# A change to a kernel

A Trainium2 kernel in raw Bass for eight cores. Each change is traced through the code before it is run; then its result is given, and at the end why.

## The inputs

From the reference program:

~~~python
D_MODEL = 1024
BATCH = 8
SEQ = 4096
DEPTH = 1
HEAD_DIM = 64
N_ATTN_HEADS = 8
N_GMLP_GROUPS = 8
D_ATTN = N_ATTN_HEADS * HEAD_DIM
D_GMLP = N_GMLP_GROUPS * HEAD_DIM
D_MIX = D_ATTN + D_GMLP
D_IN = 3 * D_ATTN + 2 * D_GMLP
DILATIONS = ((128, 1), (512, 4), (2048, 16))
ROPE_THETA = 500000.0
ROPE_DIM = HEAD_DIM // 4
CHUNK = 128
D_FF = 2816
CONV_WIDTH = 3
D_PLE = 256
LN_EPS = 1e-5
ALPHA = (2.0 * DEPTH) ** 0.25
BETA = (8.0 * DEPTH) ** -0.25
NEG_INF = -1e30
def setup_inputs(seed: int = 0) -> dict:
    key = jax.random.key(seed)
    ks = jax.random.split(key, 24)
    nrm = lambda k, shape, scale: jax.random.normal(k, shape, dtype=jnp.float32) * scale
    gain = lambda k, n: 1.0 + nrm(k, (DEPTH, n), 0.01)
    bias = lambda k, n: nrm(k, (DEPTH, n), 0.01)
    x = nrm(ks[0], (BATCH, SEQ, D_MODEL), 1.0)
    p = nrm(ks[1], (DEPTH, BATCH, SEQ, D_PLE), 1.0)
    offs = jax.random.randint(ks[2], (BATCH, 1), 0, 1024, dtype=jnp.int32)
    positions = offs + jnp.arange(SEQ, dtype=jnp.int32)[None, :]
    w_in = nrm(ks[3], (DEPTH, D_MODEL, D_IN), D_MODEL ** -0.5)
    col_scale = jnp.concatenate([jnp.ones((2 * D_ATTN,), jnp.float32),
                                 jnp.full((D_ATTN,), BETA, jnp.float32),
                                 jnp.ones((2 * D_GMLP,), jnp.float32)])
    w_in = w_in * col_scale
    return {
        "x": x,
        "p": p,
        "positions": positions,
        "w_in": w_in,
        "ln_z_g": gain(ks[4], D_GMLP),
        "ln_z_b": bias(ks[5], D_GMLP),
        "w_s": nrm(ks[6], (DEPTH, N_GMLP_GROUPS, CHUNK, CHUNK), CHUNK ** -0.5),
        "b_s": 1.0 + nrm(ks[7], (DEPTH, N_GMLP_GROUPS, CHUNK), 0.01),
        "w_o": nrm(ks[8], (DEPTH, D_MIX, D_MODEL), BETA * D_MIX ** -0.5),
        "ln1_g": gain(ks[9], D_MODEL),
        "ln1_b": bias(ks[10], D_MODEL),
        "w_ff_a": nrm(ks[11], (DEPTH, D_MODEL, D_FF), BETA * D_MODEL ** -0.5),
        "w_ff_b": nrm(ks[12], (DEPTH, D_MODEL, D_FF), BETA * D_MODEL ** -0.5),
        "conv_w": nrm(ks[13], (DEPTH, CONV_WIDTH, D_FF), CONV_WIDTH ** -0.5),
        "conv_b": bias(ks[14], D_FF),
        "w_ff_down": nrm(ks[15], (DEPTH, D_FF, D_MODEL), BETA * D_FF ** -0.5),
        "ln2_g": gain(ks[16], D_MODEL),
        "ln2_b": bias(ks[17], D_MODEL),
        "w_ple_gate": nrm(ks[18], (DEPTH, D_MODEL, D_MODEL), D_MODEL ** -0.5),
        "b_ple_gate": bias(ks[19], D_MODEL),
        "w_ple_in": nrm(ks[20], (DEPTH, D_PLE, D_MODEL), BETA * D_PLE ** -0.5),
        "ln3_g": gain(ks[21], D_MODEL),
        "ln3_b": bias(ks[22], D_MODEL),
    }
~~~

## The kernel

This version passes the check below. Parts that the changes do not touch are left out, as marked.

~~~python
import numpy as np
import concourse.bass as bass
import concourse.mybir as mybir
from concourse.bass_utils import run_bass_kernel_spmd
F32 = mybir.dt.float32
BF16 = mybir.dt.bfloat16
I32 = mybir.dt.int32
AF = mybir.ActivationFunctionType
ALU = mybir.AluOpType
S = 4096
D = 1024
DFF = 2816
NF = 22
DPLE = 256
ALPHA = float(2.0 ** 0.25)
EPS = 1e-5
PI = float(np.pi)
TWO_PI = float(2 * np.pi)
C1 = 6.28125
C2 = TWO_PI - C1
KB = 1024
NT = 8
NPT = 5
NR = 10
NCHUNK = 84
NW = 8
NACC = 64
class Tick:
    def __init__(self, nc, name):
        self.sem = nc.alloc_semaphore(name)
        self.n = 0
    def up(self, ins):
        ins.then_inc(self.sem, 1)
        self.n += 1
        return self.n
def attention_tiles():
    out = []
    for n16 in range(2):
        def tok(n, r):
            return slice(2048 * n + r, 2048 * (n + 1), 16)
        for u in range(n16 + 1):
            for j in range(4):
                out.append(dict(d=16, u=u, j=j, n16=n16,
                                blk=[(tok(n16 - u, 4 * j + i), tok(n16, 4 * j + i), None, None) for i in range(4)]))
        for w in range(4 * n16, 4 * n16 + 4):
            for u in range(2):
                blk = []
                for b in range(4):
                    n = 4 * w + b
                    if n >= u:
                        blk.append((slice(128 * (n - u), 128 * (n - u + 1)), slice(128 * n, 128 * (n + 1)), n - u,
                                    slice(128 * b, 128 * (b + 1))))
                out.append(dict(d=1, u=u, w=w, n16=n16, blk=blk))
            for u in range(2 if w else 1):
                blk = []
                for r in range(4):
                    blk.append((slice(512 * (w - u) + r, 512 * (w - u + 1), 4), slice(512 * w + r, 512 * (w + 1), 4),
                                4 * (w - u) + r, slice(r, 512, 4)))
                out.append(dict(d=4, u=u, w=w, n16=n16, blk=blk))
            out[-1]["last"] = True
    return out
def build():
    nc = bass.Bass("TRN2", target_bir_lowering=False)
    def din(name, shape, dt=F32):
        return nc.dram_tensor(name, list(shape), dt, kind="ExternalInput").ap()
# ... lines 66 to 78 left out
    LNP = ("ln1_g", "ln1_b", "ln2_g", "ln2_b", "ln3_g", "ln3_b", "b_ple_gate")
# ... lines 80 to 87 left out
    out_d = nc.dram_tensor("out", [S, D], F32, kind="ExternalOutput").ap()
    tape = nc.dram_tensor("tape", [NCHUNK, 128, D], BF16).ap()
    vscr = nc.dram_tensor("vscr", [S, 512], BF16).ap()
    rope_scr = nc.dram_tensor("rope_scr", [3, 8, S], F32).ap()
    def sb(name, shape, dt, off):
        assert off % 32 == 0, (name, off)
        return nc.alloc_sbuf_tensor_at(name, list(shape), dt, offset=int(off))
    ps = nc.alloc_psum_tensor("ps", [128, 8, 512], F32)
    psb = ps.bitcast(BF16)
    CC = sb("CC", [128, 8, S], BF16, 16 * KB)
# ... lines 98 to 101 left out
    lnst = sb("lnst", [128, 4, 2, 6], F32, c0 + 1312)
    zmv = sb("zmv", [128, 4, 4], F32, c0 + 1312 + 192)
    nhalf = sb("nhalf", [128, 1], F32, c0 + 1600)
    mvr = sb("mvr", [128, 3, 4, 4], F32, c0 + 1632)
    KT = sb("KT", [128, 4, S], BF16, 82 * KB)
    XT = [sb("XT%d" % i, [128, 8, 512], BF16, 114 * KB + 8 * KB * i) for i in range(3)]
# ... lines 108 to 116 left out
    TC = sb("TC", [128, 512], F32, 191 * KB)
    TS = sb("TS", [128, 512], F32, 193 * KB)
# ... lines 119 to 129 left out
    VB = [{d: sb("VB%d_%d" % (d, i), [128, 97, 64], BF16, 114 * KB + 37248 * i + 12416 * k)
           for k, d in enumerate((1, 4, 16))} for i in range(2)]
    PT16 = sb("PT16", [128, 2, 32, 128], BF16, 187 * KB)
    PT = [sb("PT%d" % i, [128, 2, 4, 128], BF16, 203 * KB + 2 * KB * i) for i in range(NPT)]
    rc = [sb("rc%d" % i, [128, 512], F32, 213 * KB + 2 * KB * i) for i in range(2)]
    t0 = 82 * KB
    lnp = {nm: sb("lnp_" + nm, [128, D], F32, t0 + 4 * KB * i) for i, nm in enumerate(LNP)}
    gtmp = [sb("gtmp0", [128, D], F32, 110 * KB), sb("gtmp1", [128, D], F32, 219 * KB + 128)]
    x1s = [sb("x1_0", [128, 4, D], F32, 114 * KB), sb("x1_1", [128, 4, D], F32, 151 * KB)]
    wog = [sb("wog%d" % i, [128, D], BF16, 130 * KB + 2 * KB * i) for i in range(8)]
    wple = [sb("wple%d" % i, [128, D], BF16, 146 * KB + 2 * KB * i) for i in range(2)]
    gT = sb("gT", [128, NF, 512], BF16, 167 * KB)
    pT = sb("pT_sb", [128, 2, 512], BF16, 189 * KB)
    ring = [sb("ring%d" % i, [128, D], BF16, 191 * KB + 2 * KB * i) for i in range(NR)]
    abuf = [sb("abuf%d" % i, [128, 520], F32, 211 * KB + 2080 * i) for i in range(2)]
    cacc = [sb("cacc%d" % i, [128, 512], F32, 215 * KB + 128 + 2 * KB * i) for i in range(2)]
    cw = sb("cw", [128, 3 * NF], F32, 223 * KB + 256)
    cb = sb("cb", [128, NF], F32, 223 * KB + 256 + 288)
    halo = sb("halo", [128, NF, 2], F32, 223 * KB + 256 + 384)
    G = attention_tiles()
    NG = len(G)
    def sem(name):
        return nc.alloc_semaphore(name)
    s_idf, s_masks, s_invf, s_perm = (sem(n) for n in ("idf_in", "masks_in", "invf_in", "perm_in"))
    s_wsf, s_lz = sem("wsf_in"), sem("z_params_in")
    s_pos, s_rr, s_sin = (sem(n) for n in ("pos_in", "rr_made", "sin_done"))
    s_rsc, s_tab = sem("rope_out"), sem("rope_in")
# ... lines 157 to 166 left out
    s_ones = sem("vb_ones")
    s_vb = [[sem("vb_in%d_%d" % (i, j)) for j in range(4)] for i in range(2)]
    s_sc, s_exp, s_mk, s_pv = (sem(n) for n in ("scored", "exped", "masked", "pv_done"))
    s_acc, s_rc, s_norm, s_d16 = (sem(n) for n in ("acc_done", "recip_done", "attn_done", "d16_used"))
    s_lnp, s_bpl = sem("lnp_in"), sem("bpl_in")
    s_cw, s_cb, s_halo0 = (sem(n) for n in ("cw_in", "cb_in", "halo_zero"))
    s_ring = [sem("ring_in%d" % i) for i in range(NR)]
    s_wog = [sem("wog_in%d" % i) for i in range(8)]
    s_wple = [sem("wple_in%d" % i) for i in range(2)]
    s_x = [[sem("x_in%d_%d" % (i, tt)) for tt in range(4)] for i in range(2)]
    s_pT = sem("pT_in")
    s_wo, s_x1a = sem("wo_done"), sem("x1_added")
    s_mv = [sem("ln%d_meanvar" % i) for i in (1, 2, 3)]
    s_rs = [sem("ln%d_rstd" % i) for i in (1, 2, 3)]
    s_aff = [sem("ln%d_done" % i) for i in (1, 2, 3)]
    s_tr1, s_tr2, s_ct1, s_ct2 = (sem(n) for n in ("x1_transposed", "x2_transposed", "x1T_copied", "x2T_copied"))
    s_a, s_b, s_ab, s_cc, s_c2, s_gl, s_gt = (sem(n) for n in (
        "a_done", "b_done", "a_copied", "conv_tap2", "conv_taps", "gelu_done", "gated"))
    s_dn, s_wd, s_x2 = (sem(n) for n in ("down_done", "down_chunk_used", "x2_added"))
    s_gp, s_pl, s_gb, s_th, s_gm, s_x3 = (sem(n) for n in (
        "gate_done", "ple_done", "gate_biased", "gate_tanh", "gate_times", "x3_added"))
    s_out = [sem("out%d" % tt) for tt in range(4)]
    PROJ = []
    for t8 in (0, 1):
        PROJ += [("u", t8, c) for c in range(4)] + [("z", t8, c) for c in range(4)] + [("v", t8, c) for c in range(4)]
# ... lines 192 to 194 left out
    PLACE = {key: i for i, key in enumerate(PROJ)}
    def p_tile(q):
        g = G[q % NG]
        if g["d"] == 16:
            b = 16 * g["u"] + 4 * g["j"]
            return PT16[:, :, b:b + 4, :]
        return PT[PTN[q] % NPT][:, :, 0:len(g["blk"]), :]
    PTN, PVN, WIN = {}, {}, {}
    for q in range(4 * NG):
        g = G[q % NG]
        if g["d"] != 16:
            PTN[q] = len(PTN)
            if "last" in g:
                WIN[q] = len(WIN)
            else:
                PVN[q] = len(PVN)
    PTQ = {n: q for q, n in PTN.items()}
    TR2 = (0, 1, 3, 5)
    GATE = (2, 4, 7, 10)
    PLE = (3, 5, 8, 11)
    WO = (13, 14, 16, 17)
    TR1 = (16, 17, 19, 20)
    NCU = 88
    def down_bank(tt):
        return 4 + 2 * tt if tt < 2 else 2 * tt - 4
    def ln_wait(eng, ln, w, tt):
        eng.wait_ge(s_aff[ln], 4 * w + tt + 1)
    def wo_round(w):
        return 0 if w <= 1 else 2 * (w - 1)
    def gate_round(w):
        return 2 * min(w, NW - 2) + 1
    def ring_wait(pe, m):
        pe.wait_ge(s_ring[m % NR], 16 * (m // NR + 1))
    def pe_program(pe):
        def project(key):
# ... lines 230 to 259 left out
        def rope_project(t8, j):
            pe.wait_ge(s_wqk[j], 16)
            pe.wait_ge(s_xT[t8 % 3], 16 * (t8 // 3 + 1))
            if t8:
                pe.wait_ge(s_rr1, 2 * (t8 - 1) + j + 1)
            for kc in range(8):
                ins = pe.matmul(ps[:, j, :], lhsT=wqk[j][:, 128 * kc:128 * (kc + 1)], rhs=XT[t8 % 3][:, kc, :],
                                start=(kc == 0), stop=(kc == 7))
            ins.then_inc(s_rp, 1)
        def spatial(i):
            if i == 0:
                pe.wait_ge(s_wsm, 1)
            pe.wait_ge(s_zn, i + 1)
            if i >= 2:
                pe.wait_ge(s_cg, i - 1)
            for gp in range(4):
                for hf in range(2):
                    g = 2 * gp + hf
                    ins = pe.matmul(ps[64 * hf:64 * (hf + 1), 6 + i % 2, 128 * gp:128 * (gp + 1)],
                                    lhsT=zn[i % 2][:, 64 * g:64 * (g + 1)], rhs=wsm[:, g, :], start=True, stop=True)
            ins.then_inc(s_sp, 1)
# ... lines 281 to 308 left out
        def qk(q):
            g = G[q % NG]
            hp = q // NG
            if q >= 2:
                pe.wait_ge(s_exp, q - 1)
            for i, b in enumerate(g["blk"]):
                for hh in range(2):
                    po = 64 * hh
                    ins = pe.matmul(ps[:, 2 * (q % 2) + hh, 128 * i:128 * (i + 1)], lhsT=KT[po:po + 64, hp, b[0]],
                                    rhs=CC[po:po + 64, hp, b[1]], start=True, stop=True)
            ins.then_inc(s_sc, 1)
        def values(hp, d, blk, hh):
            t = VB[hp % 2][d]
            i = 3 * blk if hh else 3 * blk + 2
            return t[:, i:i + 2, :].rearrange("p a b -> p (a b)")
        def vb_wait(hp, w):
            if w % 4 < 2:
                pe.wait_ge(s_vb[hp % 2][w // 4 * 2 + w % 4], 16 * 3 * (hp // 2 + 1))
# ... lines 327 to 359 left out
        LA = 2
# ... lines 361 to 366 left out
        def wo(w, tt, bank):
            i = 4 * w + tt
            for hf in range(2):
                for k in range(8):
                    if hf == 0:
                        pe.wait_ge(s_wog[k], 16 * (wo_round(w) + 1))
                    ins = pe.matmul(ps[:, bank + hf, :], lhsT=CC[:, k, 128 * i:128 * (i + 1)],
                                    rhs=wog[k][:, 512 * hf:512 * (hf + 1)], start=(k == 0), stop=(k == 7))
            ins.then_inc(s_wo, 1)
        def transposes(w, tt, ln, bank):
            ln_wait(pe, ln, w, tt)
            for k in range(8):
                ins = pe.transpose(out=ps[:, bank + k // 4, (k % 4) * 128:(k % 4 + 1) * 128],
                                   in_=x1s[w % 2][:, tt, 128 * k:128 * (k + 1)], identity=identf[:])
            ins.then_inc(s_tr1 if ln == 0 else s_tr2, 1)
        def gate(w, tt, bank):
            i = 4 * w + tt
            pe.wait_ge(s_ct2, i + 1)
            for hf in range(2):
                for k in range(8):
                    if hf == 0:
                        pe.wait_ge(s_wog[k], 16 * (gate_round(w) + 1))
                    ins = pe.matmul(ps[:, bank + hf, :], lhsT=CC[:, k, 128 * i:128 * (i + 1)],
                                    rhs=wog[k][:, 512 * hf:512 * (hf + 1)], start=(k == 0), stop=(k == 7))
            ins.then_inc(s_gp, 1)
        def ple(w, tt, bank):
            pe.wait_ge(s_pT, 16 * (w + 1))
            for hf in range(2):
                for k in range(2):
                    ins = pe.matmul(ps[:, bank + hf, :], lhsT=pT[:, k, 128 * tt:128 * (tt + 1)],
                                    rhs=wple[k][:, 512 * hf:512 * (hf + 1)], start=(k == 0), stop=(k == 1))
            ins.then_inc(s_pl, 1)
        def up(w, f, half):
            n = NF * w + f
            m = NCU * w + 2 * f + half
            ring_wait(pe, m)
            if f >= 2:
                if half == 0:
                    pe.wait_ge(s_cc, n - 1)
                else:
                    pe.wait_ge(s_gt, n - 1)
            elif w:
                pe.wait_ge(s_x2, 4 * (w - 1) + half + 3)
            for kc in range(8):
                ins = pe.matmul(ps[:, 2 * half + f % 2, :], lhsT=ring[m % NR][:, 128 * kc:128 * (kc + 1)],
                                rhs=CC[:, kc, 512 * w:512 * (w + 1)], start=(kc == 0), stop=(kc == 7))
            ins.then_inc(s_a if half == 0 else s_b, 1)
        def down(w, f, pair):
            ring_wait(pe, NCU * w + 44 + NF * pair + f)
            pe.wait_ge(s_gt, NF * w + f + 1)
            m = NCU * w + 44 + NF * pair + f
            for tt in (2 * pair, 2 * pair + 1):
                for hf in range(2):
                    ins = pe.matmul(ps[:, down_bank(tt) + hf, :], lhsT=gT[:, f, 128 * tt:128 * (tt + 1)],
                                    rhs=ring[m % NR][:, 512 * hf:512 * (hf + 1)], start=(f == 0), stop=(f == NF - 1))
                    if f == NF - 1 and hf == 1:
                        ins.then_inc(s_dn, 1)
            if f < NF - 1:
                ins.then_inc(s_wd, 1)
# ... lines 426 to 432 left out
        for tt in range(4):
# ... lines 434 to 436 left out
        for w in range(NW):
            pe.wait_ge(s_ct1, 4 * w + 4)
            for f in range(NF):
                up(w, f, 0)
                up(w, f, 1)
                if w:
# ... lines 443 to 446 left out
                    if f in TR2:
                        tt = TR2.index(f)
                        if tt == 0:
                            pe.wait_ge(s_x2, 4 * (w - 1) + 2)
                        else:
                            pe.wait_ge(s_ct2, 4 * (w - 1) + tt)
                        transposes(w - 1, tt, 1, 6)
                    if f in GATE:
                        tt = GATE.index(f)
                        if tt == 0:
                            pe.wait_ge(s_x2, 4 * (w - 1) + 1)
                        else:
                            pe.wait_ge(s_gm, 4 * (w - 1) + tt)
                        gate(w - 1, tt, 4)
                if w < NW - 1:
                    if f in WO:
                        tt = WO.index(f)
                        if tt:
                            pe.wait_ge(s_x1a, 4 * (w + 1) + tt)
                        elif w:
                            pe.wait_ge(s_gm, 4 * w)
                        wo(w + 1, tt, 4)
                    if f in TR1:
                        tt = TR1.index(f)
                        if tt:
                            pe.wait_ge(s_ct1, 4 * (w + 1) + tt)
                        elif w:
                            pe.wait_ge(s_ct2, 4 * w)
                        transposes(w + 1, tt, 0, 6)
            if w < NW - 1:
                pe.wait_ge(s_x1a, 4 * (w + 2))
                pe.wait_ge(s_ct1, 4 * (w + 2))
            else:
                pe.wait_ge(s_gm, 4 * w)
# ... lines 481 to 485 left out
            for f in range(NF):
                down(w, f, 1)
                if w == NW - 1:
                    if f == 9:
                        pe.wait_ge(s_x2, 4 * w + 2)
                        transposes(w, 0, 1, 6)
                    if f == 12:
# ... lines 493 to 505 left out
        ple(w, 1, 4)
        pe.wait_ge(s_x2, 4 * w + 4)
        gate(w, 2, 0)
        ple(w, 2, 2)
# ... lines 510 to 515 left out
    def act_program(act):
        for i in range(2):
            act.wait_ge(s_rr, i + 1)
            if i == 0:
                act.activation(out=rt[5][:], in_=rt[3][:], func=AF.Sin).then_inc(s_sin, 1)
                act.activation(out=rt[6][:], in_=rt[3][:], func=AF.Sin, scale=-1.0).then_inc(s_sin, 1)
            else:
                act.activation(out=rt[7][:], in_=rt[4][:], func=AF.Sin).then_inc(s_sin, 1)
        for m, (kind, t8, c) in enumerate(PROJ):
            bank = 2 + m % 4
            i = 4 * t8 + c
            act.wait_ge(s_pj, m + 1)
            if kind == "u":
                if t8:
                    act.wait_ge(s_cg, 4 * t8)
                act.activation(out=ug[:, c, :], in_=ps[:, bank, :], func=AF.Gelu).then_inc(s_ev, 1)
            elif kind == "z":
                if i >= 4:
                    act.wait_ge(s_zn, i - 3)
                act.activation(out=zg[i % 4][:], in_=ps[:, bank, :], func=AF.Gelu).then_inc(s_ev, 1)
            elif kind == "v":
                if i >= 2:
# ... lines 538 to 546 left out
        def exp(q):
# ... lines 548 to 553 left out
            elif PTN[q] >= NPT:
                old = PTQ[PTN[q] - NPT]
                if old in WIN:
                    act.wait_ge(s_acc, 2 * (WIN[old] + 1))
                else:
                    act.wait_ge(s_pv, PVN[old] + 1)
            act.activation(out=p_tile(q), in_=ps[:, 2 * (q % 2):2 * (q % 2) + 2, 0:128 * len(g["blk"])].rearrange(
                "p a (b c) -> p a b c", c=128), func=AF.Exp, scale=0.125).then_inc(s_exp, 1)
        def recip(q):
            win = WIN[q]
            r = rc[win % 2]
            if win >= 2:
                act.wait_ge(s_norm, 2 * (win - 1))
            for hh in range(2):
                dlo = 64 - 64 * hh
                act.wait_ge(s_acc, 2 * win + hh + 1)
                n = lnc.up(act.activation(out=r[dlo:dlo + 64, :], in_=ps[dlo:dlo + 64, 4 + 2 * (win % 2) + hh, :], func=AF.Ln))
                act.wait_ge(lnc.sem, n)
                act.activation(out=r[dlo:dlo + 64, :], in_=r[dlo:dlo + 64, :], func=AF.Exp, scale=-1.0).then_inc(s_rc, 1)
        for q in range(4 * NG + 2):
            if q < 4 * NG:
                exp(q)
            if q >= 2 and q - 2 in WIN:
                recip(q - 2)
        def copy_T(w, tt, tr, ct, bank):
            i = 4 * w + tt
            act.wait_ge(tr, i + 1)
            act.copy(out=CC[:, :, 128 * i:128 * (i + 1)],
                     in_=ps[:, bank:bank + 2, :].rearrange("p a (k c) -> p (a k) c", c=128)).then_inc(ct, 1)
        def tanh(w, tt):
            i = 4 * w + tt
            act.wait_ge(s_gb, i + 1)
            act.activation(out=gtmp[tt % 2][:], in_=gtmp[tt % 2][:], func=AF.Tanh, scale=0.5).then_inc(s_th, 1)
        ac = Tick(nc, "act_halo_chain")
        act.wait_ge(s_cw, 16)
        act.wait_ge(s_cb, 16)
        act.wait_ge(s_halo0, 1)
        for tt in range(4):
            copy_T(0, tt, s_tr1, s_ct1, 2 * tt)
        saved = ac.n
        for w in range(NW):
            for f in range(NF):
                if w and f - 1 in TR2:
                    copy_T(w - 1, TR2.index(f - 1), s_tr2, s_ct2, 6)
                if w < NW - 1 and f - 1 in TR1:
                    copy_T(w + 1, TR1.index(f - 1), s_tr1, s_ct1, 6)
                n = NF * w + f
                aj = f % 2
                if n >= 2:
                    act.wait_ge(s_c2, n - 1)
                act.wait_ge(ac.sem, saved)
                ac.up(act.copy(out=abuf[aj][:, 0:2], in_=halo[:, f, :]))
                act.wait_ge(s_a, n + 1)
                act.copy(out=abuf[aj][:, 2:514], in_=ps[:, f % 2, :]).then_inc(s_ab, 1)
                if n >= 2:
                    act.wait_ge(s_gt, n - 1)
                act.activation(out=cacc[aj][:], in_=ps[:, f % 2, :], func=AF.Identity,
                               scale=cw[:, 2 * NF + f:2 * NF + f + 1], bias=cb[:, f:f + 1]).then_inc(s_cc, 1)
                act.wait_ge(s_ab, n + 1)
                saved = ac.up(act.copy(out=halo[:, f, :], in_=abuf[aj][:, 512:514]))
                if w and f - 1 in GATE:
                    tanh(w - 1, GATE.index(f - 1))
                act.wait_ge(s_c2, n + 1)
                act.activation(out=cacc[aj][:], in_=cacc[aj][:], func=AF.Gelu).then_inc(s_gl, 1)
        for tt in range(4):
            copy_T(NW - 1, tt, s_tr2, s_ct2, 6)
            if tt:
                tanh(NW - 1, tt - 1)
        tanh(NW - 1, 3)
    def dve_program(dve):
        ch = Tick(nc, "dve_chain")
        dve.memset(halo[:], 0.0).then_inc(s_halo0, 1)
        dve.wait_ge(s_invf, 16)
        dve.wait_ge(s_pos, 16)
        n = ch.up(dve.tensor_copy(out=rt[0][:], in_=pos_i[:]))
        dve.wait_ge(ch.sem, n)
        n = ch.up(dve.tensor_scalar(out=rt[1][:], in0=rt[0][:], scalar1=invf[:, 0:1], scalar2=None, op0=ALU.mult))
        dve.wait_ge(ch.sem, n)
        for shifted in range(2):
            src, rr = rt[1 + shifted], rt[3 + shifted]
            if shifted:
                n = ch.up(dve.tensor_scalar(out=src[:], in0=rt[1][:], scalar1=PI / 2, scalar2=None, op0=ALU.add))
                dve.wait_ge(ch.sem, n)
            n = ch.up(dve.tensor_scalar(out=ki[:], in0=src[:], scalar1=1.0 / TWO_PI, scalar2=None, op0=ALU.mult))
            dve.wait_ge(ch.sem, n)
            n = ch.up(dve.scalar_tensor_tensor(out=rr[:], in0=ki[:], scalar=-C1, in1=src[:], op0=ALU.mult, op1=ALU.add))
            dve.wait_ge(ch.sem, n)
            n = ch.up(dve.scalar_tensor_tensor(out=rr[:], in0=ki[:], scalar=-C2, in1=rr[:], op0=ALU.mult, op1=ALU.add))
            dve.wait_ge(ch.sem, n)
            n = ch.up(dve.tensor_scalar(out=rt[0][:], in0=rr[:], scalar1=PI, scalar2=TWO_PI, op0=ALU.is_gt, op1=ALU.mult))
            dve.wait_ge(ch.sem, n)
            n = ch.up(dve.tensor_tensor(out=rr[:], in0=rr[:], in1=rt[0][:], op=ALU.subtract))
            dve.wait_ge(ch.sem, n)
            n = ch.up(dve.tensor_scalar(out=rt[0][:], in0=rr[:], scalar1=-PI, scalar2=TWO_PI, op0=ALU.is_lt, op1=ALU.mult))
            dve.wait_ge(ch.sem, n)
            n = ch.up(dve.tensor_tensor(out=rr[:], in0=rr[:], in1=rt[0][:], op=ALU.add))
            dve.wait_ge(ch.sem, n)
            n = ch.up(dve.tensor_scalar(out=rr[:], in0=rr[:], scalar1=PI, scalar2=-PI, op0=ALU.min, op1=ALU.max))
            dve.wait_ge(ch.sem, n)
            dve.tensor_copy(out=ki[:, 0:1], in_=rr[:, 0:1]).then_inc(s_rr, 1)
# ... lines 654 to 656 left out
        dve.tensor_tensor(out=wsm[:], in0=wsf[:], in1=mLU[:, 0, :].unsqueeze(1).broadcast_to([128, 8, 128]),
                          op=ALU.mult).then_inc(s_wsm, 1)
        def rope(t8, j):
            n = 2 * t8 + j
# ... lines 661 to 664 left out
            k = ch.up(dve.tensor_tensor(out=t2[0:64, :], in0=ps[64:128, j, :], in1=TS[64:128, :], op=ALU.mult))
            dve.tensor_tensor(out=t2[64:128, :], in0=ps[0:64, j, :], in1=TS[0:64, :], op=ALU.mult).then_inc(s_rr1, 1)
            dve.wait_ge(ch.sem, k)
            dve.wait_ge(s_rr1, n + 1)
            if t8 >= 2:
                dve.wait_ge(s_ev, PLACE[("qk", t8 - 2, 4 * j + 3)] + 1)
            dve.tensor_tensor(out=rqk[t8 % 2][j][:], in0=t1[:], in1=t2[:], op=ALU.add).then_inc(s_rope, 1)
        def z_stats(i):
            dve.wait_ge(s_ev, PLACE[("z", i // 4, i % 4)] + 1)
            if i:
                dve.wait_ge(s_zmv, i)
            if i >= 4:
                dve.wait_ge(s_zn, i - 3)
            n = ch.up(dve.bn_stats(out=lnst[:, 0, 0, :], in_=zg[i % 4][:]))
            dve.wait_ge(ch.sem, n)
            dve.bn_aggr(out=zmv[:, i % 4, 0:2], in_=lnst[:, 0, 0:1, :]).then_inc(s_zmv, 1)
        def z_affine(i):
            dve.wait_ge(s_zrs, i + 1)
            n = ch.up(dve.scalar_tensor_tensor(out=zg[i % 4][:], in0=zg[i % 4][:], scalar=zmv[:, i % 4, 0:1], in1=lzg[:],
                                               op0=ALU.subtract, op1=ALU.mult))
            if i >= 2:
                dve.wait_ge(s_sp, i - 1)
            dve.wait_ge(ch.sem, n)
            dve.scalar_tensor_tensor(out=zn[i % 2][:], in0=zg[i % 4][:], scalar=zmv[:, i % 4, 2:3], in1=lzb[:],
                                     op0=ALU.mult, op1=ALU.add).then_inc(s_zn, 1)
        def z_out(i):
            bank = 6 + i % 2
            t8, c = i // 4, i % 4
            dve.wait_ge(s_sp, i + 1)
            dve.wait_ge(s_ev, PLACE[("u", t8, 3)] + 1)
            n = ch.up(dve.tensor_tensor(out=ps[:, bank, :], in0=ps[:, bank, :], in1=bsb[:].rearrange("p a b -> p (a b)"),
                                        op=ALU.add))
            dve.wait_ge(ch.sem, n)
            dve.tensor_tensor(out=CC[:, 4:8, 128 * i:128 * (i + 1)], in0=ps[:, bank, :].rearrange("p (a b) -> p a b", b=128),
                              in1=ug[:, :, 128 * c:128 * (c + 1)], op=ALU.mult).then_inc(s_cg, 1)
        dve.wait_ge(s_lz, 16 * 10)
        for t8 in range(NT):
# ... lines 702 to 717 left out
        def mask(q):
            g = G[q % NG]
            n = len(g["blk"])
            dve.wait_ge(s_exp, q + 1)
            dve.tensor_tensor(out=p_tile(q), in0=p_tile(q),
                              in1=mLU[:, g["u"], :].unsqueeze(1).unsqueeze(1).broadcast_to([128, 2, n, 128]),
                              op=ALU.mult).then_inc(s_mk, 1)
        def attn_out(q):
            win = WIN[q]
            hp, w = win // 8, win % 8
            for hh in range(2):
                po = 64 * hh
                dve.wait_ge(s_rc, 2 * win + hh + 1)
                dve.tensor_tensor(out=CC[po:po + 64, hp, 512 * w:512 * (w + 1)], in0=ps[po:po + 64, 4 + 2 * (win % 2) + hh, :],
                                  in1=rc[win % 2][64 - po:128 - po, :], op=ALU.mult).then_inc(s_norm, 1)
        for q in range(4 * NG + 2):
            if q < 4 * NG:
                mask(q)
            if q >= 2 and q - 2 in WIN:
                attn_out(q - 2)
        def halves(ap):
            return ap.rearrange("p (a b) -> p a b", a=2)
        def meanvar(ln, w, tt, added):
            i = 4 * w + tt
            dve.wait_ge(added, i + 1)
            if i:
                dve.wait_ge(s_mv[ln], i)
            for c in range(2):
                n = ch.up(dve.bn_stats(out=lnst[:, ln, c, :], in_=x1s[w % 2][:, tt, 512 * c:512 * (c + 1)]))
            dve.wait_ge(ch.sem, n)
            if w:
                ln_wait(dve, ln, w - 1, tt)
            dve.bn_aggr(out=mvr[:, ln, tt, 0:2], in_=lnst[:, ln, 0:2, :]).then_inc(s_mv[ln], 1)
        def affine(ln, w, tt):
            x1 = x1s[w % 2]
            i = 4 * w + tt
            dve.wait_ge(s_rs[ln], i + 1)
            dve.wait_ge(s_mv[ln], i + 1)
            n = ch.up(dve.scalar_tensor_tensor(out=x1[:, tt, :], in0=x1[:, tt, :], scalar=mvr[:, ln, tt, 0:1],
                                               in1=lnp["ln%d_g" % (ln + 1)][:], op0=ALU.subtract, op1=ALU.mult))
            dve.wait_ge(ch.sem, n)
            dve.scalar_tensor_tensor(out=x1[:, tt, :], in0=x1[:, tt, :], scalar=mvr[:, ln, tt, 2:3],
                                     in1=lnp["ln%d_b" % (ln + 1)][:], op0=ALU.mult, op1=ALU.add).then_inc(s_aff[ln], 1)
        def add1(w, tt, bank):
            x1 = x1s[w % 2]
            dve.wait_ge(s_x[w % 2][tt], 16 * (w // 2 + 1))
            dve.wait_ge(s_wo, 4 * w + tt + 1)
            dve.scalar_tensor_tensor(out=halves(x1[:, tt, :]), in0=halves(x1[:, tt, :]), scalar=ALPHA,
                                     in1=ps[:, bank:bank + 2, :], op0=ALU.mult, op1=ALU.add).then_inc(s_x1a, 1)
        def add2(w, tt):
            x1 = x1s[w % 2]
            dve.wait_ge(s_dn, 4 * w + tt + 1)
            ln_wait(dve, 0, w, tt)
            dve.scalar_tensor_tensor(out=halves(x1[:, tt, :]), in0=halves(x1[:, tt, :]), scalar=ALPHA,
                                     in1=ps[:, down_bank(tt):down_bank(tt) + 2, :], op0=ALU.mult, op1=ALU.add).then_inc(s_x2, 1)
        def gate_bias(w, tt, bank):
            i = 4 * w + tt
            dve.wait_ge(s_gp, i + 1)
            if i >= 2:
                dve.wait_ge(s_x3, i - 1)
            dve.tensor_tensor(out=halves(gtmp[tt % 2][:]), in0=ps[:, bank:bank + 2, :], in1=halves(lnp["b_ple_gate"][:]),
                              op=ALU.add).then_inc(s_gb, 1)
        def gate_times(w, tt, bank):
            i = 4 * w + tt
            gt = gtmp[tt % 2]
            dve.wait_ge(s_th, i + 1)
            dve.wait_ge(s_pl, i + 1)
            dve.scalar_tensor_tensor(out=halves(gt[:]), in0=halves(gt[:]), scalar=1.0, in1=ps[:, bank:bank + 2, :],
                                     op0=ALU.add, op1=ALU.mult).then_inc(s_gm, 1)
        def add3(w, tt):
            i = 4 * w + tt
            x1 = x1s[w % 2]
            dve.wait_ge(s_gm, i + 1)
            ln_wait(dve, 1, w, tt)
            dve.wait_ge(s_tr2, i + 1)
            dve.scalar_tensor_tensor(out=x1[:, tt, :], in0=x1[:, tt, :], scalar=2.0 * ALPHA, in1=gtmp[tt % 2][:],
                                     op0=ALU.mult, op1=ALU.add).then_inc(s_x3, 1)
        dve.wait_ge(s_cw, 16)
        dve.wait_ge(s_lnp, 16 * 6)
        for tt in range(4):
            add1(0, tt, 2 * tt)
            meanvar(0, 0, tt, s_x1a)
            if tt:
                affine(0, 0, tt - 1)
        affine(0, 0, 3)
        for w in range(NW):
            if w == 1:
                dve.wait_ge(s_bpl, 16)
            for f in range(NF):
                n = NF * w + f
                aj = f % 2
                if w:
                    if f == 0:
                        add2(w - 1, 2)
                        add2(w - 1, 3)
                    if f - 1 in GATE:
                        gate_bias(w - 1, GATE.index(f - 1), 4)
                    if f - 1 in PLE:
                        gate_times(w - 1, PLE.index(f - 1), 4)
                if w < NW - 1 and f - 1 in WO:
                    add1(w + 1, WO.index(f - 1), 4)
                dve.wait_ge(s_ab, n + 1)
                dve.wait_ge(s_cc, n + 1)
                k = ch.up(dve.scalar_tensor_tensor(out=cacc[aj][:], in0=abuf[aj][:, 1:513], scalar=cw[:, NF + f:NF + f + 1],
                                                   in1=cacc[aj][:], op0=ALU.mult, op1=ALU.add))
                dve.wait_ge(ch.sem, k)
                dve.scalar_tensor_tensor(out=cacc[aj][:], in0=abuf[aj][:, 0:512], scalar=cw[:, f:f + 1], in1=cacc[aj][:],
                                         op0=ALU.mult, op1=ALU.add).then_inc(s_c2, 1)
                if w:
                    if f == 0:
                        meanvar(1, w - 1, 2, s_x2)
                    if f == 1:
                        affine(1, w - 1, 2)
                        meanvar(1, w - 1, 3, s_x2)
                    if f == 2:
                        affine(1, w - 1, 3)
                    if f - 2 in PLE:
                        affine(2, w - 1, PLE.index(f - 2))
                    if f - 1 in PLE:
                        add3(w - 1, PLE.index(f - 1))
                        meanvar(2, w - 1, PLE.index(f - 1), s_x3)
                if w < NW - 1 and f - 2 in WO:
                    affine(0, w + 1, WO.index(f - 2))
                if w < NW - 1 and f - 1 in WO:
                    meanvar(0, w + 1, WO.index(f - 1), s_x1a)
                dve.wait_ge(s_gl, n + 1)
                dve.wait_ge(s_b, n + 1)
                if f == 0 and w:
                    dve.wait_ge(s_dn, 4 * w)
                dve.tensor_tensor(out=gT[:, f, :], in0=cacc[aj][:], in1=ps[:, 2 + f % 2, :], op=ALU.mult).then_inc(s_gt, 1)
            add2(w, 0)
            meanvar(1, w, 0, s_x2)
            add2(w, 1)
            affine(1, w, 0)
            meanvar(1, w, 1, s_x2)
            affine(1, w, 1)
        w = NW - 1
        gate_bias(w, 0, 4)
        gate_times(w, 0, 4)
        add3(w, 0)
        meanvar(2, w, 0, s_x3)
        add2(w, 2)
        meanvar(1, w, 2, s_x2)
        add2(w, 3)
        affine(1, w, 2)
        meanvar(1, w, 3, s_x2)
        gate_bias(w, 1, 4)
        affine(1, w, 3)
        affine(2, w, 0)
        gate_times(w, 1, 4)
        add3(w, 1)
        meanvar(2, w, 1, s_x3)
        gate_bias(w, 2, 0)
        affine(2, w, 1)
        gate_times(w, 2, 2)
        add3(w, 2)
        meanvar(2, w, 2, s_x3)
        gate_bias(w, 3, 4)
        affine(2, w, 2)
        gate_times(w, 3, 0)
        add3(w, 3)
        meanvar(2, w, 3, s_x3)
        affine(2, w, 3)
    def pool_program(pool):
        pool.dma_start(out=perm[:], in_=perm_d).then_inc(s_perm, 16)
        for j in range(2):
            pool.dma_start(out=wqk[j][:], in_=wqk_d[j]).then_inc(s_wqk[j], 16)
        def load_xT(t8):
            if t8 >= 3:
                pool.wait_ge(s_xfree, t8 - 2)
            pool.dma_start(out=XT[t8 % 3][:], in_=xT_d[:, 512 * t8:512 * (t8 + 1)].rearrange("(k p) t -> p k t", p=128)
                           ).then_inc(s_xT[t8 % 3], 16)
        load_xT(0)
        for c in range(4):
# ... lines 892 to 899 left out
        load_xT(2)
        pc = Tick(nc, "pool_chain")
        n = pc.up(pool.memset(nhalf[:], -0.5))
        pool.wait_ge(pc.sem, n)
        made = 0
        def convert(count):
            nonlocal made
            for m in range(made, made + count):
                pool.dma_start(out=tape[m], in_=wch_d[m]).then_inc(s_tape[m % 4], 16)
            made += count
        for t8 in range(NT):
            if 2 <= t8 < NT - 1:
                load_xT(t8 + 1)
            for i in range(4 * t8, 4 * t8 + 4):
                pool.wait_ge(s_zmv, i + 1)
                n = pc.up(pool.tensor_scalar(out=zmv[:, i % 4, 1:2], in0=zmv[:, i % 4, 1:2], scalar1=EPS, scalar2=None, op0=ALU.add))
                pool.wait_ge(pc.sem, n)
                pool.tensor_tensor(out=zmv[:, i % 4, 2:3], in0=zmv[:, i % 4, 1:2], in1=nhalf[:], op=ALU.pow).then_inc(s_zrs, 1)
            if t8:
                convert(6)
        pool.wait_ge(s_pj, len(PROJ))
        for i in range(2):
            if i:
                pool.wait_ge(s_cg, 32)
            for d in (1, 4, 16):
                pool.memset(VB[i][d][:, 0:97:3, :], 1.0).then_inc(s_ones, 1)
        convert(14)
        for hp in range(2):
            pool.wait_ge(s_acc, 16 * hp + 8)
            convert(14)
        def rstd(ln, w, tt):
            i = 4 * w + tt
            pool.wait_ge(s_mv[ln], i + 1)
            n = pc.up(pool.tensor_scalar(out=mvr[:, ln, tt, 1:2], in0=mvr[:, ln, tt, 1:2],
                                         scalar1=EPS * (4.0 if ln == 2 else 1.0), scalar2=None, op0=ALU.add))
            pool.wait_ge(pc.sem, n)
            pool.tensor_tensor(out=mvr[:, ln, tt, 2:3], in0=mvr[:, ln, tt, 1:2], in1=nhalf[:],
                               op=ALU.pow).then_inc(s_rs[ln], 1)
        def load_p(w):
            pool.dma_start(out=pT[:], in_=pT_d[:, 512 * w:512 * (w + 1)].rearrange("(k p) t -> p k t", p=128)).then_inc(s_pT, 16)
        pool.wait_ge(s_norm, 64)
        load_p(0)
        for tt in range(4):
            rstd(0, 0, tt)
        for w in range(NW):
            if w:
                for tt in range(4):
# ... lines 947 to 959 left out
        for tt in (1, 2, 3):
            rstd(2, NW - 1, tt)
    def sp_program(sp):
# ... lines 963 to 979 left out
        def load_tables(t8):
            cs = slice(512 * t8, 512 * (t8 + 1))
            if t8:
                sp.wait_ge(s_rope, 2 * t8)
            sp.dma_start(out=TC[:], in_=rope_scr[2][:, cs].unsqueeze(0).broadcast_to([16, 8, 512])).then_inc(s_tab, 16)
            sp.dma_start(out=TS[0:64, :], in_=rope_scr[0][:, cs].unsqueeze(0).broadcast_to([8, 8, 512])).then_inc(s_tab, 16)
            sp.dma_start(out=TS[64:128, :], in_=rope_scr[1][:, cs].unsqueeze(0).broadcast_to([8, 8, 512])).then_inc(s_tab, 16)
# ... lines 987 to 1004 left out
            def blocks(d, lo, n):
                return vb[d][:, 3 * lo:3 * (lo + n), :].rearrange("p (b e) c -> p b (e c)", e=3)[:, :, 64:192]
# ... lines 1007 to 1014 left out
        def load_x(w, tt):
            i = 4 * w + tt
            sp.dma_start(out=x1s[w % 2][:, tt, :], in_=x_d[128 * i:128 * (i + 1), :]).then_inc(s_x[w % 2][tt], 16)
        def store(w, tt):
            i = 4 * w + tt
            ln_wait(sp, 2, w, tt)
            sp.dma_start(out=out_d[128 * i:128 * (i + 1), :], in_=x1s[w % 2][:, tt, :]).then_inc(s_out[tt], 16)
        def load_wo():
            for k in range(8):
                sp.dma_start(out=wog[k][:], in_=tape[k]).then_inc(s_wog[k], 16)
        def load_wg():
            for k in range(8):
                sp.dma_start(out=wog[k][:], in_=tape[74 + k]).then_inc(s_wog[k], 16)
        def ring_load(m):
            w, c = divmod(m, NCU)
            if m >= NR:
# ... lines 1031 to 1039 left out
                else:
                    sp.wait_ge(s_a, NF * uw + uc // 2 + 1)
            sp.dma_start(out=ring[m % NR][:], in_=tape[8 + (c if c < 66 else c - NF)]).then_inc(s_ring[m % NR], 16)
        sp.wait_ge(s_acc, 48)
        for i in range(4):
            sp.wait_ge(s_tape[i], 16 * (NCHUNK // 4))
        load_wo()
        for tt in range(4):
            load_x(0, tt)
        for nm in LNP[:6]:
            sp.dma_start(out=lnp[nm][:], in_=ln_d[nm][0, :].partition_broadcast(128)).then_inc(s_lnp, 16)
        for k in range(2):
            sp.dma_start(out=wple[k][:], in_=tape[82 + k]).then_inc(s_wple[k], 16)
        sp.wait_ge(s_norm, 64)
        for m in range(NR):
            ring_load(m)
        sp.dma_start(out=lnp[LNP[6]][:], in_=ln_d[LNP[6]][0, :].partition_broadcast(128)).then_inc(s_bpl, 16)
        for tt in range(4):
            load_x(1, tt)
# ... lines 1059 to 1081 left out
        for tt in range(4):
            store(NW - 1, tt)
        for tt in range(4):
# ... lines 1085 to 1087 left out
        def _(pe):
            pe_program(pe)
        @block.scalar
        def _(act):
            act_program(act)
        @block.vector
        def _(dve):
            dve_program(dve)
        @block.gpsimd
        def _(pool):
            pool_program(pool)
        @block.sync
        def _(sp):
            sp_program(sp)
    return nc
def _consts():
    j = np.arange(128)[:, None]
    i = np.arange(128)[None, :]
    maskL = (j <= i).astype(np.float32)
    maskU = (j >= i).astype(np.float32)
    ident = np.eye(128, dtype=np.float32)
    inv8 = np.float32(500000.0) ** (-(np.arange(0, 16, 2, dtype=np.float32)) / np.float32(16.0))
    invf = np.ascontiguousarray(np.tile(inv8, 16)[:, None].astype(np.float32))
    return ident, maskL, maskU, invf
def _prep_shared(inp):
    f = lambda a: np.ascontiguousarray(np.asarray(a, dtype=np.float32))
    w_in = f(inp["w_in"][0])
    def by_rows(w):
        return np.ascontiguousarray(w.reshape(8, 128, 128).transpose(1, 0, 2).reshape(128, D))
    rope_cols = np.array([h * 64 + half * 8 + i for half in range(2) for h in range(8) for i in range(8)])
    wqk = [by_rows(w_in[:, rope_cols]), by_rows(w_in[:, 512 + rope_cols])]
    keep = np.tile(np.arange(64) >= 16, 2)
# ... lines 1120 to 1155 left out
_NC_CACHE = {}
# ... lines 1157 to 1174 left out
~~~

## The check

Each version is built for the chip and then run in the instruction-level simulator with its race detector on. The run must end, and the outputs must be finite and agree with the reference within bounds. A version can fail by a data race, a semaphore race, a deadlock, NaN or inf, wrong values, a read of memory that it has not written, or a refusal by the build. The simulator fills memory that was never written with NaN and refuses most reads of bytes that still belong to an earlier tile.

## Change 1, to the kernel above

~~~diff
--- before.py
+++ after.py
@@ -21,7 +21,7 @@
 KB = 1024
 NT = 8
 NPT = 5
-NR = 10
+NR = 9
 NCHUNK = 84
 NW = 8
 NACC = 64
@@ -141,6 +141,7 @@
     gT = sb("gT", [128, NF, 512], BF16, 167 * KB)
     pT = sb("pT_sb", [128, 2, 512], BF16, 189 * KB)
     ring = [sb("ring%d" % i, [128, D], BF16, 191 * KB + 2 * KB * i) for i in range(NR)]
+    junk = sb("junk", [128, D], BF16, 209 * KB)
     abuf = [sb("abuf%d" % i, [128, 520], F32, 211 * KB + 2080 * i) for i in range(2)]
     cacc = [sb("cacc%d" % i, [128, 512], F32, 215 * KB + 128 + 2 * KB * i) for i in range(2)]
     cw = sb("cw", [128, 3 * NF], F32, 223 * KB + 256)
@@ -176,7 +177,8 @@
     s_x = [[sem("x_in%d_%d" % (i, tt)) for tt in range(4)] for i in range(2)]
     s_pT = sem("pT_in")
     s_wo, s_x1a = sem("wo_done"), sem("x1_added")
-    s_mv = [sem("ln%d_meanvar" % i) for i in (1, 2, 3)]
+    s_nm = [sem("ln%d_mean" % i) for i in (1, 2, 3)]
+    s_mv = [sem("ln%d_squares" % i) for i in (1, 2, 3)]
     s_rs = [sem("ln%d_rstd" % i) for i in (1, 2, 3)]
     s_aff = [sem("ln%d_done" % i) for i in (1, 2, 3)]
     s_tr1, s_tr2, s_ct1, s_ct2 = (sem(n) for n in ("x1_transposed", "x2_transposed", "x1T_copied", "x2T_copied"))
@@ -580,16 +582,27 @@
             act.wait_ge(tr, i + 1)
             act.copy(out=CC[:, :, 128 * i:128 * (i + 1)],
                      in_=ps[:, bank:bank + 2, :].rearrange("p a (k c) -> p (a k) c", c=128)).then_inc(ct, 1)
+        def squares(ln, w, tt):
+            act.wait_ge(s_nm[ln], 4 * w + tt + 1)
+            if order:
+                act.wait_ge(s_mv[order[-1][0]], order[-1][1])
+            order.append((ln, 4 * w + tt + 1))
+            act.activation(out=junk[:], in_=x1s[w % 2][:, tt, :], func=AF.Square, bias=mvr[:, ln, tt, 0:1],
+                           accum_out=mvr[:, ln, tt, 1:2]).then_inc(s_mv[ln], 1)
         def tanh(w, tt):
             i = 4 * w + tt
             act.wait_ge(s_gb, i + 1)
             act.activation(out=gtmp[tt % 2][:], in_=gtmp[tt % 2][:], func=AF.Tanh, scale=0.5).then_inc(s_th, 1)
         ac = Tick(nc, "act_halo_chain")
+        order = []
         act.wait_ge(s_cw, 16)
         act.wait_ge(s_cb, 16)
         act.wait_ge(s_halo0, 1)
         for tt in range(4):
-            copy_T(0, tt, s_tr1, s_ct1, 2 * tt)
+            squares(0, 0, tt)
+            if tt:
+                copy_T(0, tt - 1, s_tr1, s_ct1, 2 * tt - 2)
+        copy_T(0, 3, s_tr1, s_ct1, 6)
         saved = ac.n
         for w in range(NW):
             for f in range(NF):
@@ -615,11 +628,23 @@
                     tanh(w - 1, GATE.index(f - 1))
                 act.wait_ge(s_c2, n + 1)
                 act.activation(out=cacc[aj][:], in_=cacc[aj][:], func=AF.Gelu).then_inc(s_gl, 1)
+                if w and f < 2:
+                    squares(1, w - 1, 2 + f)
+                if w and f - 1 in PLE:
+                    squares(2, w - 1, PLE.index(f - 1))
+                if w < NW - 1 and f - 1 in WO:
+                    squares(0, w + 1, WO.index(f - 1))
+            squares(1, w, 0)
+            squares(1, w, 1)
         for tt in range(4):
+            if tt >= 2:
+                squares(1, NW - 1, tt)
             copy_T(NW - 1, tt, s_tr2, s_ct2, 6)
             if tt:
                 tanh(NW - 1, tt - 1)
+                squares(2, NW - 1, tt - 1)
         tanh(NW - 1, 3)
+        squares(2, NW - 1, 3)
     def dve_program(dve):
         ch = Tick(nc, "dve_chain")
         dve.memset(halo[:], 0.0).then_inc(s_halo0, 1)
@@ -737,24 +762,16 @@
                 attn_out(q - 2)
         def halves(ap):
             return ap.rearrange("p (a b) -> p a b", a=2)
-        def meanvar(ln, w, tt, added):
-            i = 4 * w + tt
-            dve.wait_ge(added, i + 1)
-            if i:
-                dve.wait_ge(s_mv[ln], i)
-            for c in range(2):
-                n = ch.up(dve.bn_stats(out=lnst[:, ln, c, :], in_=x1s[w % 2][:, tt, 512 * c:512 * (c + 1)]))
-            dve.wait_ge(ch.sem, n)
+        def sum_of(ln, w, tt):
             if w:
                 ln_wait(dve, ln, w - 1, tt)
-            dve.bn_aggr(out=mvr[:, ln, tt, 0:2], in_=lnst[:, ln, 0:2, :]).then_inc(s_mv[ln], 1)
+            return mvr[:, ln, tt, 3:4]
         def affine(ln, w, tt):
             x1 = x1s[w % 2]
             i = 4 * w + tt
             dve.wait_ge(s_rs[ln], i + 1)
-            dve.wait_ge(s_mv[ln], i + 1)
             n = ch.up(dve.scalar_tensor_tensor(out=x1[:, tt, :], in0=x1[:, tt, :], scalar=mvr[:, ln, tt, 0:1],
-                                               in1=lnp["ln%d_g" % (ln + 1)][:], op0=ALU.subtract, op1=ALU.mult))
+                                               in1=lnp["ln%d_g" % (ln + 1)][:], op0=ALU.add, op1=ALU.mult))
             dve.wait_ge(ch.sem, n)
             dve.scalar_tensor_tensor(out=x1[:, tt, :], in0=x1[:, tt, :], scalar=mvr[:, ln, tt, 2:3],
                                      in1=lnp["ln%d_b" % (ln + 1)][:], op0=ALU.mult, op1=ALU.add).then_inc(s_aff[ln], 1)
@@ -763,13 +780,15 @@
             dve.wait_ge(s_x[w % 2][tt], 16 * (w // 2 + 1))
             dve.wait_ge(s_wo, 4 * w + tt + 1)
             dve.scalar_tensor_tensor(out=halves(x1[:, tt, :]), in0=halves(x1[:, tt, :]), scalar=ALPHA,
-                                     in1=ps[:, bank:bank + 2, :], op0=ALU.mult, op1=ALU.add).then_inc(s_x1a, 1)
+                                     in1=ps[:, bank:bank + 2, :], op0=ALU.mult, op1=ALU.add,
+                                     accum_out=sum_of(0, w, tt)).then_inc(s_x1a, 1)
         def add2(w, tt):
             x1 = x1s[w % 2]
             dve.wait_ge(s_dn, 4 * w + tt + 1)
             ln_wait(dve, 0, w, tt)
             dve.scalar_tensor_tensor(out=halves(x1[:, tt, :]), in0=halves(x1[:, tt, :]), scalar=ALPHA,
-                                     in1=ps[:, down_bank(tt):down_bank(tt) + 2, :], op0=ALU.mult, op1=ALU.add).then_inc(s_x2, 1)
+                                     in1=ps[:, down_bank(tt):down_bank(tt) + 2, :], op0=ALU.mult, op1=ALU.add,
+                                     accum_out=sum_of(1, w, tt)).then_inc(s_x2, 1)
         def gate_bias(w, tt, bank):
             i = 4 * w + tt
             dve.wait_ge(s_gp, i + 1)
@@ -791,12 +810,11 @@
             ln_wait(dve, 1, w, tt)
             dve.wait_ge(s_tr2, i + 1)
             dve.scalar_tensor_tensor(out=x1[:, tt, :], in0=x1[:, tt, :], scalar=2.0 * ALPHA, in1=gtmp[tt % 2][:],
-                                     op0=ALU.mult, op1=ALU.add).then_inc(s_x3, 1)
+                                     op0=ALU.mult, op1=ALU.add, accum_out=sum_of(2, w, tt)).then_inc(s_x3, 1)
         dve.wait_ge(s_cw, 16)
         dve.wait_ge(s_lnp, 16 * 6)
         for tt in range(4):
             add1(0, tt, 2 * tt)
-            meanvar(0, 0, tt, s_x1a)
             if tt:
                 affine(0, 0, tt - 1)
         affine(0, 0, 3)
@@ -824,59 +842,45 @@
                 dve.scalar_tensor_tensor(out=cacc[aj][:], in0=abuf[aj][:, 0:512], scalar=cw[:, f:f + 1], in1=cacc[aj][:],
                                          op0=ALU.mult, op1=ALU.add).then_inc(s_c2, 1)
                 if w:
-                    if f == 0:
-                        meanvar(1, w - 1, 2, s_x2)
                     if f == 1:
                         affine(1, w - 1, 2)
-                        meanvar(1, w - 1, 3, s_x2)
                     if f == 2:
                         affine(1, w - 1, 3)
                     if f - 2 in PLE:
                         affine(2, w - 1, PLE.index(f - 2))
                     if f - 1 in PLE:
                         add3(w - 1, PLE.index(f - 1))
-                        meanvar(2, w - 1, PLE.index(f - 1), s_x3)
                 if w < NW - 1 and f - 2 in WO:
                     affine(0, w + 1, WO.index(f - 2))
-                if w < NW - 1 and f - 1 in WO:
-                    meanvar(0, w + 1, WO.index(f - 1), s_x1a)
                 dve.wait_ge(s_gl, n + 1)
                 dve.wait_ge(s_b, n + 1)
                 if f == 0 and w:
                     dve.wait_ge(s_dn, 4 * w)
                 dve.tensor_tensor(out=gT[:, f, :], in0=cacc[aj][:], in1=ps[:, 2 + f % 2, :], op=ALU.mult).then_inc(s_gt, 1)
             add2(w, 0)
-            meanvar(1, w, 0, s_x2)
             add2(w, 1)
             affine(1, w, 0)
-            meanvar(1, w, 1, s_x2)
             affine(1, w, 1)
         w = NW - 1
         gate_bias(w, 0, 4)
         gate_times(w, 0, 4)
         add3(w, 0)
-        meanvar(2, w, 0, s_x3)
         add2(w, 2)
-        meanvar(1, w, 2, s_x2)
         add2(w, 3)
         affine(1, w, 2)
-        meanvar(1, w, 3, s_x2)
         gate_bias(w, 1, 4)
         affine(1, w, 3)
         affine(2, w, 0)
         gate_times(w, 1, 4)
         add3(w, 1)
-        meanvar(2, w, 1, s_x3)
         gate_bias(w, 2, 0)
         affine(2, w, 1)
         gate_times(w, 2, 2)
         add3(w, 2)
-        meanvar(2, w, 2, s_x3)
         gate_bias(w, 3, 4)
         affine(2, w, 2)
         gate_times(w, 3, 0)
         add3(w, 3)
-        meanvar(2, w, 3, s_x3)
         affine(2, w, 3)
     def pool_program(pool):
         pool.dma_start(out=perm[:], in_=perm_d).then_inc(s_perm, 16)
@@ -927,11 +931,17 @@
         for hp in range(2):
             pool.wait_ge(s_acc, 16 * hp + 8)
             convert(14)
+        def mean(ln, w, tt):
+            i = 4 * w + tt
+            pool.wait_ge((s_x1a, s_x2, s_x3)[ln], i + 1)
+            pool.tensor_scalar(out=mvr[:, ln, tt, 0:1], in0=mvr[:, ln, tt, 3:4], scalar1=-1.0 / D, scalar2=None,
+                               op0=ALU.mult).then_inc(s_nm[ln], 1)
         def rstd(ln, w, tt):
             i = 4 * w + tt
+            mean(ln, w, tt)
             pool.wait_ge(s_mv[ln], i + 1)
-            n = pc.up(pool.tensor_scalar(out=mvr[:, ln, tt, 1:2], in0=mvr[:, ln, tt, 1:2],
-                                         scalar1=EPS * (4.0 if ln == 2 else 1.0), scalar2=None, op0=ALU.add))
+            n = pc.up(pool.tensor_scalar(out=mvr[:, ln, tt, 1:2], in0=mvr[:, ln, tt, 1:2], scalar1=1.0 / D,
+                                         scalar2=EPS * (4.0 if ln == 2 else 1.0), op0=ALU.mult, op1=ALU.add))
             pool.wait_ge(pc.sem, n)
             pool.tensor_tensor(out=mvr[:, ln, tt, 2:3], in0=mvr[:, ln, tt, 1:2], in1=nhalf[:],
                                op=ALU.pow).then_inc(s_rs[ln], 1)
~~~

### Trace

1. The hunks in order.
 - `NR` goes from 10 to 9: `ring[9]` disappears, and `m % NR` and `s_ring` change.
 - `junk` is added at 209 KB, bf16, 2 KB.
 - `s_nm` is new. `s_mv` now means "squares done".
 - ACT gains `squares` (writes `junk` and `mvr` column 1), an `order` list, and calls in the prologue, main loop and tail.
 - DVE loses `meanvar`. `sum_of` gives an `accum_out` in `mvr` column 3 to `add1`, `add2` and `add3`. `affine` adds column 0 instead of subtracting it and drops its `s_mv` wait. The meanvar calls go away.
 - Pool gains `mean` (column 3 to column 0, increments `s_nm`). `rstd` calls it, then scales column 1 by 1/D and adds EPS.

2. Ring and `junk`. Nine slots occupy 191 to 209 KB. `junk` takes 209 to 211 KB, and `abuf` starts at 211 KB. In attention `PT[3]` lies at 203 + 6 = 209 KB. Can `squares(0,0,0)` overwrite `PT[3]` in use? It waits for `s_nm[0] >= 1`. Pool issues that mean only after `pool.wait_ge(s_norm, 64)`, and the last attention multiply follows the PV matmuls through `s_rc` and `s_acc`. Closed by that wait.

3. `ring_load`'s release waits and the SP interleaving are partly left out. `ring_wait` uses `m % NR` and `16 * (m // NR + 1)` consistently: m=8 waits for slot 8 at 16, and m=9 waits for slot 0 at 32. Whether hidden SP lines tolerate one slot less is not shown.

4. Arithmetic. Column 0 is -sum/1024; Square with scale 1 and that bias gives (x-mean)², summed into column 1. `rstd` forms sum/1024 + EPS and then the power -0.5. `affine` computes (x + (-mean))*g, then *rstd + b. The values agree with the removed form. The Trainium skill states that ACTIVATE computes func(scale*in+bias) and that its accumulator output adds the fp32 results along the free dimension, so bf16 `junk` does not limit the sum.

5. Ownership of `mvr`. Shape `[128, 3, 4, 4]` has column 3. Column 3 is written by the add, read by Pool after `s_x1a`/`s_x2`/`s_x3`. Column 0 is read by ACT after `s_nm`; column 1 by Pool after `s_mv`. Is `affine` safe without its `s_mv` wait? `s_rs` is raised by a Pool instruction that follows `pool.wait_ge(s_mv[ln], i + 1)`, so it implies both the square and the mean. For reuse, `sum_of` emits `ln_wait(dve, ln, w - 1, tt)` while arguments are evaluated, hence before the add; at w=1, tt=0 that is `s_aff >= 1`. Closed.

6. `junk` written twice by ACT: each `squares` waits for the preceding one through `order[-1]`. Example: `(0,4)` precedes `squares(1,0,0)`, so it waits for `s_mv[0] >= 4`. At w=0, however, WO squares intervene, so the last entry before `squares(1,0,0)` is really `(0,8)`; the example is corrected, and the rule holds. `s_mv` has one incrementing engine.

7. The deeper question is engine order, because ACT now blocks on DVE adds through Pool while DVE blocks on ACT through `s_rs`. Prologue: DVE runs add1(0), add1(1), affine(0), add1(2), affine(1), and so on. ACT runs squares(0), squares(1), copy_T(0), squares(2). squares(1) needs only add1(1), which precedes affine(0). This advances.

8. A middle trip, w=1. At f=0 DVE does `add2(0,2)`, `add2(0,3)` and the taps; ACT does the gelu, then `squares(1,0,2)`. At f=1 the taps precede `affine(1,0,2)`, which needs that square. At f=1 ACT does `squares(1,0,3)` after its gelu; `affine(1,0,3)` comes at f=2. For PLE, `add3` at f=4 is issued before DVE's `s_gl` wait, squares(2) follows gelu f=4, and affine is at f=5. For WO, add1 is at f=14, the square after gelu 14, and affine at f=15. At the end of w, ACT squares (1,1,0) and (1,1,1) need two add2 calls, both before `affine(1,w,0)`. The printed ACT and DVE orders agree. Pool's `rstd` order inside its loop is left out.

9. The tail, w=7, has hand-written orders on both sides. ACT, from `for tt in range(4)`:
 - tt=0: copy_T(0).
 - tt=1: copy_T(1), tanh(0), squares(2,7,0).
 - tt=2: squares(1,7,2), copy_T(2), tanh(1), squares(2,7,1).
 - tt=3: squares(1,7,3), copy_T(3), tanh(2), squares(2,7,2).
 - then tanh(3), squares(2,7,3).

 DVE: gate_bias(0), gate_times(0), add3(0), add2(2), add2(3), affine(1,2), gate_bias(1), affine(1,3), affine(2,0), gate_times(1), add3(1), and so on.

10. Can each ACT entry proceed? squares(2,7,0) needs add3(0), which needs tanh(0), already issued. squares(1,7,2) needs add2(2), next on DVE; it then frees affine(1,2), transposes(7,2) and copy_T(2). tanh(1) needs gate_bias(1), which stands before affine(1,3). All of these can advance.

11. Next on ACT is `squares(2, NW - 1, tt - 1)` with tt=2. It executes `act.wait_ge(s_nm[2], 4*7+1+1)`, that is 30. The thirtieth increment of `s_nm[2]` is `mean(2,7,1)`, behind `pool.wait_ge(s_x3, 30)`. `s_x3` reaches 30 only by `add3(7,1)`.

12. Where is DVE? `affine(1, w, 3)` stands before `gate_times(w, 1, 4)` and `add3(w, 1)`. It waits for `s_rs[1] >= 4*7+3+1 = 32`. Pool raises that in `rstd(1,7,3)` after `pool.wait_ge(s_mv[1], 32)`. With `meanvar` gone, only `squares(1,7,3)` gives the 32nd increment of `s_mv[1]`. On ACT it is issued at tt=3, after the blocked squares(2,7,1).

13. Could another path break this loop? `s_mv[1]` totals four per w, so tile 3 of w=7 is exactly 32. `s_rs[1]` likewise counts one per `rstd`. The Trainium skill calls the ScalarE and VectorE queues strict FIFO, so squares(1,7,3) cannot pass squares(2,7,1), and add3(7,1) cannot pass affine(1,7,3). No hidden Pool order helps: mean(2,7,1) lacks `s_x3`, and rstd(1,7,3) lacks `s_mv`. The cycle is ACT squares(2,7,1) → Pool mean(2,7,1) → DVE add3(7,1) → DVE affine(1,7,3) → Pool rstd(1,7,3) → ACT squares(1,7,3) → ACT squares(2,7,1).

14. The removed version had no such edge: `meanvar(1, w, 3, s_x2)` ran on DVE itself, immediately before gate_bias(1), so `s_mv[1]` reached 32 without ACT. Remaining places: operand legality of the accumulators shows no objection on the printed lines (columns are fp32, `[128,1]`; Pool touches only SBUF).

15. Weighing: the memory, count and arithmetic checks closed. The hidden SP and Pool orders are only possible risks. The tail cycle of steps 11 to 13 is certain on every schedule. The forecast is that the kernel runs to the last window and then stalls with ACT, Pool and DVE waiting on one another.

Verdict before the run: it deadlocks (chance of passing: 3 in 100).

### Result

The version deadlocked.

~~~text
DeadlockException: Deadlock detected!
simulate(): machine quiescent with 5 timeline(s) still parked — deadlock:
  Core 0: PL waits for ACT, ACT waits for PL.
  Core 0: PL is stuck at I-23014 (EventSemaphore, just before kernel.py:943): ln2_squares (Sem202) is 31 and must be >= 32. ACT I-18602 (Activation, kernel.py:590) would add 1, but comes 5 instructions after I-18597, where ACT is stuck.
  Core 0: ACT is stuck at I-18597 (EventSemaphore, just before kernel.py:590): ln3_mean (Sem200) is 29 and must be >= 30. PL I-23019 (TensorScalarPtr, kernel.py:937) would add 1, but comes 5 instructions after I-23014, where PL is stuck; 2 more instructions would add to it.
  Core 0: PE is stuck at I-14951 (EventSemaphore, just before kernel.py:381): ln2_done (Sem208) is 31 and must be >= 32. DVE I-22139 (TensorScalarPtr, kernel.py:776) would add 1, but comes 3 instructions after I-22136, where DVE is stuck.
  Core 0: DVE is stuck at I-22136 (EventSemaphore, just before kernel.py:773): ln2_rstd (Sem205) is 31 and must be >= 32. PL I-23017 (TensorTensor, kernel.py:946) would add 1, but comes 3 instructions after I-23014, where PL is stuck.
  Core 0: SP is stuck at I-24861 (EventSemaphore, just before kernel.py:1031): ln3_done (Sem209) is 28 and must be >= 29. DVE I-22143 (TensorScalarPtr, kernel.py:776) would add 1, but comes 7 instructions after I-22136, where DVE is stuck; 3 more instructions would add to it.
~~~

## Trying a fix

Steps 11 to 13 found it: ACT at ln3_mean 29 of 30 is `squares(2,7,1)`, issued before `squares(1,7,3)`, whose ln2_squares 32 Pool needs; DVE's ln2_rstd and PE's ln2_done then stay at 31. ACT must issue the layer-2 square of tile 3 first.

~~~diff
--- before.py
+++ after.py
@@ -641,7 +641,10 @@
                 squares(1, NW - 1, tt)
             copy_T(NW - 1, tt, s_tr2, s_ct2, 6)
+            if tt == 3:
+                squares(2, NW - 1, 1)
             if tt:
                 tanh(NW - 1, tt - 1)
-                squares(2, NW - 1, tt - 1)
+                if tt != 2:
+                    squares(2, NW - 1, tt - 1)
         tanh(NW - 1, 3)
         squares(2, NW - 1, 3)
~~~

After `tanh(7,1)` ACT now runs `squares(1,7,3)` and `copy_T(7,3)`, which need only `add2(7,3)` and `affine(1,7,3)`, then `squares(2,7,1)`, before DVE's `affine(2,7,1)` needs it. Each square is still issued once and `order` keeps the `junk` chain. The first tile's square stays early, as Pool likely needs. The left-out PE tail and a value or race fault hidden by the stall remain as smaller risks. Chance of passing: 88 in 100.

The patched version passed the check.

The run confirms the new tail order in the simulator; the patched version was not run on a chip. The patch cures the fault and keeps all of the change, but `squares(2,7,1)` can no longer go ahead of `copy_T(7,3)`. "which need only `add2(7,3)` and `affine(1,7,3)`" is false: `squares(1,7,3)` also waits for Pool's mean and, through `order`, for `squares(1,7,2)`. The forecast guessed at Pool's left-out order.

## Why change 1 failed

The deciding rule is that a wait blocks everything later on its engine. The Trainium skill calls these queues strict FIFO, so a chip would hang too; not run. The earlier kernel was protected because `meanvar(1, w, 3, s_x2)` ran on DVE and raised `s_mv[1]` without ACT.

The trace in hindsight. The forecast was right. Steps 11 to 13 decided it. The trace's cycle through DVE is real; the message names the shorter one between Pool and ACT.

Step 7 is false in "squares(1) needs only add1(1)": it also waits for `s_mv[0] >= 1` through `order`, and its mean stands behind `rstd(0,0,0)` on Pool. The prologue still advances.

Step 4 is false for the third norm in "sum/1024 + EPS", as is step 1 in "adds EPS": the code adds 4.0 * EPS there.

Steps 3 and 8 left hidden SP and Pool orders open. The message shows Pool placing `rstd(1,7,3)` ahead of the thirtieth mean. The patched version keeps nine ring slots, so step 3's doubt is settled for the simulator.

To carry over. When a statistic moves from the engine that consumes it to another in-order engine, list each engine's order in every part of the program, the hand-written tail included, and confirm that no moved call stands behind a wait that needs its own result.
